# A change to a kernel

A Trainium2 kernel in raw Bass. Each change is traced through the code before it is run; then its result is given, and at the end why.

## The inputs

From the reference program:

~~~python
D_MODEL = 1024
BATCH = 1
SEQ = 1024
DEPTH = 1
D_MIX = D_MODEL
GROUP_WIDTH = D_MIX // 4
BLOCK_Q = 128
SB_HEADS = 4
SB_HEAD_DIM = GROUP_WIDTH // SB_HEADS
DA_HEADS = 4
DA_V_DIM = GROUP_WIDTH // DA_HEADS
DA_QK_DIM = DA_V_DIM // 2
DA_SUBLN_EPS = 1e-5
CONV_WIDTH = 3
RW_HEADS = 4
RW_HEAD_DIM = GROUP_WIDTH // RW_HEADS
RW_DECAY_RANK = 32
RW_A_RANK = 32
RW_GATE_RANK = 64
RW_LN_EPS = 64e-5
REL_BUCKETS = 32
REL_MAX_DIST = 128
N_EXPERTS = 16
N_EXPERT_GROUPS = 4
EXPERTS_PER_GROUP = N_EXPERTS // N_EXPERT_GROUPS
TOP_K = 2
D_EXPERT = 256
LN_EPS = 1e-5
DEEPNORM_ALPHA = (2 * DEPTH) ** 0.25
DEEPNORM_BETA = (8 * DEPTH) ** -0.25
SB_COLS = 3 * GROUP_WIDTH
DA_COLS = 3 * GROUP_WIDTH
SC_COLS = 3 * GROUP_WIDTH
RW_COLS = 3 * GROUP_WIDTH + RW_DECAY_RANK + RW_A_RANK + RW_GATE_RANK
P_IN = SB_COLS + DA_COLS + SC_COLS + RW_COLS
IN_SPLITS = [SB_COLS, SB_COLS + DA_COLS, SB_COLS + DA_COLS + SC_COLS]
kernel_name = 'hybrid_parallel_groups_grouped_moe'
~~~

The reference program's inputs, by name, type and shape:

~~~text
x: float32 [1, 1024, 1024]
w_in: float32 [1, 1024, 3200]
w_out: float32 [1, 1024, 1024]
da_lambda: float32 [1, 4, 32]
da_subln: float32 [1, 64]
sc_conv: float32 [1, 3, 256]
rw_mu: float32 [1, 896]
rw_vecs: float32 [1, 7, 256]
rw_w_up: float32 [1, 32, 256]
rw_a_up: float32 [1, 32, 256]
rw_g_up: float32 [1, 64, 256]
ln_gain: float32 [1, 2, 1024]
ln_bias: float32 [1, 2, 1024]
rel_bias: float32 [32, 4]
router_w: float32 [1024, 16]
router_b: float32 [16]
moe_w_in: float32 [1, 16, 1024, 512]
moe_w_down: float32 [1, 16, 256, 1024]
~~~

## The kernel

This version passes the check below. Parts that the changes do not touch are left out, as marked.

~~~python
import math
from contextlib import ExitStack, nullcontext
import numpy as np
import concourse.bass as bass
from concourse import mybir
F32 = mybir.dt.float32
I32 = mybir.dt.int32
ALU = mybir.AluOpType
ACT = mybir.ActivationFunctionType
AX = mybir.AxisListType
D, T, P = 1024, 1024, 128
KD = D // P
NT = T // P
GW = 256
HD = 64
RW_COLS = 3 * GW + 128
P_IN = 9 * GW + RW_COLS
NE, FE = 16, 256
EPG = 4
ALPHA = 2 ** 0.25
LAM_INIT = 0.8 - 0.6
DECAY = math.exp(-0.5)
NEG = -1e30
BLOCKS = NE + (2 * T - NE) // P
NBP = 32
SB0, DA0, SC0, RW0 = 0, 3 * GW, 6 * GW, 9 * GW
BUCKETS, MAX_DIST = 32, 128
LT5 = 3 * P
RW_SHARE = 3.0
IDENT, SU, UI, SL, ONES, BO, BM, M1, M1T, MB, NEGD, SCANM, NCST = 0, 1, 2, 3, 4, 5, 6, 7, 8, 9, 15, 16, 17
def constants():
    r = np.arange(P)
    row, col = r[:, None], r[None, :]
    c = np.zeros((P, NCST, P), np.float32)
    c[:, IDENT] = row == col
    c[:, SU] = row < col
    c[:, UI] = row <= col
    c[:, SL] = row > col
    c[:, ONES] = 1
    c[:, BO] = row // HD == col // HD
    c[:, BM] = (row // HD == col // HD) / HD
    def level(b):
        return (row // (2 * b) == col // (2 * b)) & (row // b % 2 == 1) & (col // b % 2 == 0)
    c[:, M1] = level(1)
    c[:, M1T] = level(1).T
    for n in range(6):
        c[:, MB + n] = level(2 << n)
    c[:, NEGD] = np.where(row > col, 0.0, NEG)
    c[:, SCANM] = np.broadcast_to(col != 0, (P, P))
    d = 2 * P - 1 - np.arange(LT5)
    n = np.maximum(d, 0)
    nf = np.maximum(n, 1).astype(np.float32)
    big = 16 + (np.log(nf / np.float32(16)) / np.float32(math.log(MAX_DIST / 16)) * np.float32(16)).astype(np.int32)
    bucket = np.where(n < 16, n, np.minimum(big, BUCKETS - 1))
    hot = np.zeros((BUCKETS + 1, LT5), np.float32)
    hot[bucket[d >= 0], np.nonzero(d >= 0)[0]] = 1
    hot[BUCKETS, d < 0] = NEG
    s = np.zeros((P, 64), np.float32)
    s[:, 0:NBP] = np.arange(NBP)
    s[0:32, 32] = -2.0
    s[32:, 32] = -1.0
    s[:, 33], s[:, 34], s[:, 35] = 64e-5, 1e-5, 1.0
    tok = (np.arange(NT)[None, :] * P + r[:, None]).astype(np.int32)
    return {"c_mats": c.reshape(P, NCST * P), "c_hot": hot, "c_small": s, "c_tok": tok}
def layer_kernel(nc, x, w_in, w_out, da_lambda, da_subln, sc_conv, rw_mu, rw_vecs, rw_w_up, rw_a_up, rw_g_up,
                 ln_gain, ln_bias, rel_bias, router_w, router_b, moe_w_in, moe_w_down,
                 c_mats, c_hot, c_small, c_tok, out):
    ctx = ExitStack()
    with ctx:
        ctx.enter_context(nc.allow_non_contiguous_dma("small parameter columns"))
        def sb(name, shape, dt=F32):
            return ctx.enter_context(nc.sbuf_tensor(name, shape, dt))
        def sem(name):
            return ctx.enter_context(nc.semaphore(name))
        bias_d = nc.dram_tensor("bias_d", [4, P * LT5], F32)
        x1_d = nc.dram_tensor("x1_d", [T, D], F32)
        y_d = nc.dram_tensor("y_d", [BLOCKS * P, D], F32)
        slot_d = nc.dram_tensor("slot_d", [NBP * P, 1], I32)
        cst = sb("cst", [P, NCST, P])
        small = sb("small", [P, 64])
        tok = sb("tok", [P, NT], I32)
        mu = sb("mu", [P, 7])
        vecs = sb("vecs", [P, 7, 2])
        conv = sb("conv", [P, 3, 2])
        subg = sb("subg", [P, 1])
        relb = sb("relb", [BUCKETS, 4])
        lp = sb("lp", [P, 4, 32])
        lam = sb("lam", [P, 8])
        low_up = sb("low_up", [P, GW])
        rwr = sb("rwr", [P, KD, NE])
        rbias = sb("rbias", [P, NE])
        dfac = sb("dfac", [P, 2, NT])
        smid = sb("smid", [P, 2, NT])
        stat = sb("stat", [P, 64])
        mixT = sb("mixT", [P, 8, T])
        qk = sb("qk", [P, 8, T])
        vt = sb("vt", [P, NT, 2 * GW])
        mid = sb("mid", [P, 6 * T + 7 * (T + 1)])
        sc = mid[:, 0:6 * T].rearrange("p (j t) -> p j t", j=6)
        rw = mid[:, 6 * T:].rearrange("p (j t) -> p j t", j=7)
        arena = sb("arena", [P, 16 * 1024])
        def region(at, *dims):
            n = 1
            for d in dims:
                n *= d
            v = arena[:, at:at + n]
            if len(dims) == 2:
                return v.rearrange("p (a b) -> p a b", a=dims[0])
            if len(dims) == 3:
                return v.rearrange("p (a b c) -> p a b c", a=dims[0], b=dims[1])
            return v
        def C(i):
            return cst[:, i, :]
        pz = [ctx.enter_context(nc.psum_tensor(f"pz{i}", [P, 1024], F32)) for i in range(2)]
        pb = [ctx.enter_context(nc.psum_tensor(f"pb{i}", [P, 512], F32)) for i in range(4)]
        bank = [pz[0][:, 0:512], pz[0][:, 512:1024], pz[1][:, 0:512], pz[1][:, 512:1024]] + [b[:, :] for b in pb]
        names = """kk_scale ln_done rw_rstd da_rstd mats_in consts zeroed x_turned xT_ready fill_done fill_evac mix_diff mixed low_exp low_ready aux_done aux_evac
            aux_devac conv_u conv_done sq_ready decay_ready decays bonus_ready rwe_done
            bias_up bias_rows bias_evac bias_st bias_far
            x_init rw_init mean_done centred squared var_done rw_out
            sb_z sb_soft sb_log sb_w da_z da_max da_prob da_factor da_scaled da_attn at_t at_wT at_o at_evac
            da_sq da_ms da_done lam_prod lam_exp rw_fill rw_evac rw_copied rw_vevac
            wout_in xr_in op_done op_sum ln_stat ln_norm ln_gain x1_ready x1_st x1_t x1_tev rl_done rl_ev route_exp route_sel cnt_done
            slot_zero slot_sc slot_in gather up_done exp_g gate_step gated h_t h_tev down_done y_ev xg_t xg_tev
            y_zero y_scaled fin_stat fin_norm fin_gain fin_ready out_st gb_in ids_ready vchain achain pchain""".split()
        S = {n: sem(n) for n in names}
        x_in = [sem(f"x_in{i}") for i in range(4)]
        w_arr = [sem(f"w_arr{i}") for i in range(4)]
        wv_in = sem("wv_in")
        t5_in = sem("t5_in")
        wd_in = [sem(f"wd_in{i}") for i in range(2)]
        we_in = [sem(f"we_in{i}") for i in range(2)]
        xg_in = [sem(f"xg_in{i}") for i in range(2)]
        y_st = [sem(f"y_st{i}") for i in range(2)]
        yg_in = [sem(f"yg_in{i}") for i in range(4)]
        block = ctx.enter_context(nc.Block())
        xT = region(0, KD, T)
        wring = region(8192, 4, KD, P)
        xs = region(12288, 4, T)
        wv = region(12288, KD, 512)
        tiles = []
        for s, c in ((6, 768), (2, 256), (3, 384), (0, 0), (1, 128), (4, 512), (5, 640)):
# ... lines 143 to 149 left out
        NTILE, V_AT = len(tiles), 13
        NFILL = 2 * NTILE + NT
        rw_order = [6, 2, 3, 0, 1, 4, 5]
        fills = [("f", t, half) for half in range(2) for t in range(4)]
        def fills_until(t):
            return t + 5 if t < 4 else 2 * t + 2 + (NT if t >= V_AT else 0)
# ... lines 156 to 166 left out
        NCONST = 17
        shared = [("LT", "RP"), ("X", "U"), ("RbT",), ("RkT",), ("XT",), ("AkT", "W", "NG")]
        cbs = [{n: region(h * 3328 + i * 512, 4, P) for i, names_ in enumerate(shared) for n in names_} for h in range(2)]
        for h in range(2):
            cbs[h]["AkV"] = region(h * 3328 + 3072, 4, HD)
        tm = {n: region(6656 + i * 512, 4, P) for i, n in enumerate("abkv")}
        st = rw[:, 6, 1:T + 1].rearrange("p (j n c) -> p j n c", j=2, n=NT)
        KEYS = ["LT", "L", "RbT", "AkT", "RkT", "AkV"]
# ... lines 175 to 185 left out
        NRW = len(rw_fills)
# ... lines 187 to 190 left out
        def da_logits(it, m):
            i = items[it][1]
            c0 = 512 * (it % 2) if i < 4 else 0
            return pz[m][:, c0:c0 + (i + 1) * P]
        items = [("sb", i, hh) for i in range(NT) for hh in range(4)] + [("da", i, hh) for i in range(NT) for hh in range(4)]
        NI, NSB = len(items), len(items) // 2
# ... lines 197 to 200 left out
        def evacuator(g):
            return "act" if rw_fills[g][2] in ("Ta", "Tb", "Tk", "Tv", "AkV", "U", "Y") else "dve"
        evacs = {e: [sum(evacuator(f) == e for f in range(g + 1)) for g in range(NRW)] for e in ("act", "dve")}
        def rw_operands(g):
            m, h, key = rw_fills[g]
            lev = int(key[-1]) if key[-1].isdigit() else 0
            need = {"AkV": "AkT", "U": "XT5", "RP": "U", "NG": "U", "S0": "NG", "S1": "S0", "Y": "S0"}.get(key)
            if key[0] == "W":
                need = f"X{lev - 1}" if lev else "LT"
            elif key[0] == "X":
                need = f"W{lev}"
            return max(g - 2, at[m, h, need] if need else 0)
        def parts(it):
            return 1 + items[it][1] // 4
        def make_plan():
            lanes = {}
            HOP = 0.4
            def add(eng, step, cost, *deps):
                lanes.setdefault((eng, step[0]), []).append((step, cost, [d for d in deps if d]))
            def vec(n):
                return 0.06 + n / 960
            def sca(n):
                return 0.2 + n / 1200
# ... lines 224 to 292 left out
            counted = ("z", "s", "t", "v")
            work = {r: sum(c for (e, k), q in lanes.items() if e == "pe" and k in (("rw",) if r else counted) for _, c, _ in q) for r in (True, False)}
            spent = {True: 0.0, False: 0.0}
            done, free = {}, {e: 0.0 for e in ("pe", "dve", "act", "pool", "sp")}
# ... lines 297 to 300 left out
            while len(done) < sum(map(len, lanes.values())):
# ... lines 302 to 312 left out
                key, eng, kind = best
                step, cost, _ = lanes[eng, kind][head[eng, kind]]
                head[eng, kind] += 1
                free[eng] = done[step] = key[0] + cost
                plan[eng].append(step)
                if eng == "pe" and kind in ("rw",) + counted:
                    spent[kind == "rw"] += cost
            return plan
        plan = make_plan()
        wout = mid[:, 0:8192].rearrange("p (k n) -> p k n", k=KD)
        x1T = mid[:, 8192:9216].rearrange("p (k t) -> p k t", k=KD)
        rms_sq, rms_dev = (mid[:, 9216 + 256 * k:9472 + 256 * k].rearrange("p (j t) -> p j t", j=2) for k in range(2))
        rms_bank = bank[7][:, 0:256]
        x1 = region(0, NT, T)
        gb = qk[:, 0:4, :]
        rt = region(8192, 768)
        rt2 = region(8960, 480)
        rl = region(9440, NT, NE)
        we = [mid[:, i * 6144:(i + 1) * 6144] for i in range(2)]
        weu = [w[:, 0:4096].rearrange("p (k n) -> p k n", k=KD) for w in we]
        wed = [w[:, 4096:6144].rearrange("p (k n) -> p k n", k=2) for w in we]
        xg = [mixT[:, i, :] for i in range(2)]
        xgT = [mixT[:, 2 + i, :].rearrange("p (k t) -> p k t", k=KD) for i in range(2)]
        yb = [mixT[:, 4 + i, :] for i in range(2)]
        hb = [mixT[:, 6, i * 512:i * 512 + 256] for i in range(2)]
        eb = [mixT[:, 6, i * 512 + 256:i * 512 + 512] for i in range(2)]
        hTb = [mixT[:, 7, i * 256:(i + 1) * 256].rearrange("p (k t) -> p k t", k=2) for i in range(2)]
        slots = sb("slots", [P, 2, NT], I32)
        gates = sb("gates", [P, 2, NT])
        ids = sb("ids", [P, NBP], I32)
        slot_tok = sb("slot_tok", [P, NBP], I32)
        def used_blocks(eng):
            return eng.value_load(ids[0:1, NBP - 1:NBP], min_val=NE, max_val=BLOCKS)
        def when_used(eng, used, b):
            return eng.If(used > b) if b >= NE else nullcontext()
        def sum_bufs(i):
            return mixT[:, 2 * (i % 4), :], mixT[:, 2 * (i % 4) + 1, :]
        def fin_stat(i):
            return [stat[:, 48 + 4 * (i % 4) + k:49 + 4 * (i % 4) + k] for k in range(4)]
        @block.sync
        def _(sp):
            const = S["consts"]
            sp.dma_start(cst[:, :, :], c_mats.rearrange("p (i c) -> p i c", c=P)).then_inc(S["mats_in"], 16)
            def load_w(t):
                if t >= 4:
                    sp.wait_ge(S["fill_done"], fills_until(t - 4))
                c0 = tiles[t][0]
                sp.dma_start(wring[:, t % 4], w_in[0, :, c0:c0 + P].rearrange("(k p) c -> p k c", p=P)).then_inc(w_arr[t % 4], 16)
            for i in range(NT):
# ... lines 362 to 364 left out
                if i % 2:
                    load_w(i // 2)
            sp.dma_start(small[:, :], c_small).then_inc(const, 16)
            sp.dma_start(tok[:, :], c_tok).then_inc(const, 16)
            sp.dma_start(mu[:, :], rw_mu.rearrange("o (j p) -> p (o j)", p=P)).then_inc(const, 16)
            sp.dma_start(hot, c_hot).then_inc(const, 16)
# ... lines 371 to 386 left out
            for t in range(4, NTILE):
                if t == 6:
                    sp.wait_ge(S["zeroed"], 1)
                    zeros = vt[:, 0:2, :].rearrange("p a n -> p (a n)").unsqueeze(1).to_broadcast([P, BLOCKS - NE, D])
                    sp.dma_start(y_d[NE * P:, :].rearrange("(b p) n -> p b n", p=P), zeros).then_inc(S["y_zero"], 16)
# ... lines 392 to 397 left out
            for h in range(4):
                src = bass.AP(bias_d, h * P * LT5 + P - 1, [[LT5 - 1, P], [1, 2 * P]])
                sp.dma_start(t5[:, h, :], src).then_inc(t5_in, 16)
            sp.wait_ge(S["sb_z"], NSB)
# ... lines 402 to 410 left out
            def load_up(b, e):
                if b >= 2:
                    sp.wait_ge(S["up_done"], b - 1)
                sp.dma_start(weu[b % 2], moe_w_in[0, bass.ds(e, 1), :, :].rearrange("o (k p) n -> p (o k) n", p=P)).then_inc(we_in[b % 2], 16)
            def load_down(b, e):
                if b >= 2:
                    sp.wait_ge(S["down_done"], b - 1)
                sp.dma_start(wed[b % 2], moe_w_down[0, bass.ds(e, 1), :, :].rearrange("o (k p) n -> p (o k) n", p=P)).then_inc(wd_in[b % 2], 16)
            def store_y(b):
                sp.wait_ge(S["y_ev"], 2 * (b + 1))
                sp.dma_start(y_d[b * P:(b + 1) * P, :], yb[b % 2]).then_inc(y_st[b % 2], 16)
            sp.wait_ge(S["op_done"], 2 * NT)
# ... lines 423 to 426 left out
            for b in range(1, BLOCKS):
                with when_used(sp, used, b):
                    e = sp.value_load(ids[0:1, b:b + 1], min_val=0, max_val=NE - 1)
                    load_up(b, e)
                    load_down(b, e)
                if b >= 2:
                    with when_used(sp, used, b - 2):
                        store_y(b - 2)
            for b in (BLOCKS - 2, BLOCKS - 1):
                with when_used(sp, used, b):
                    store_y(b)
            for i in range(NT):
                sp.wait_ge(S["fin_ready"], i + 1)
                sp.dma_start(out[0, i * P:(i + 1) * P, :], x1[:, i, :]).then_inc(S["out_st"], 16)
            sp.wait_ge(S["out_st"], 16 * NT)
        @block.gpsimd
        def _(pool):
            pool.memset(rw[:, :, 0:1], 0.0)
            pool.memset(vt[:, 0:2, :], 0.0)
            pool.memset(ids[:, :], 0).then_inc(S["zeroed"], 1)
            pool.wait_ge(S["zeroed"], 1)
            pool.dma_start(slot_d[:, :].rearrange("(b p) o -> p (b o)", p=P), ids[:, :]).then_inc(S["slot_zero"], 16)
            for m, s in enumerate(rw_order):
                pool.wait_ge(S["fill_evac"], fills_until(m))
                if m >= 4:
                    pool.wait_ge(S["mixed"], m - 3)
                pool.tensor_tensor(mixT[:, m % 4, :], rw[:, s, 0:T], rw[:, s, 1:T + 1], ALU.subtract).then_inc(S["mix_diff"], 1)
            pool.wait_ge(S["fill_evac"], 26)
            for j in range(2):
                pool.tensor_tensor(sc[:, 2 + j, :], sc[:, 2 + j, :], sc[:, 4 + j, :], ALU.mult).then_inc(S["conv_u"], 1)
            for step, n in plan["pool"]:
                if step == "init":
                    m, h = n // 2, n % 2
                    pool.wait_ge(S["rw_evac"], evacs["dve"][at[m, h, "L"]])
                    idb = C(IDENT).unsqueeze(1).to_broadcast([P, 4, P])
                    cb = cbs[h]
                    pool.tensor_tensor(cb["X"], cb["X"], idb, ALU.add)
                    pool.tensor_tensor(cb["XT"], cb["LT"], C(M1T).unsqueeze(1).to_broadcast([P, 4, P]), ALU.mult).then_inc(S["pchain"], 1)
                    pool.wait_ge(S["pchain"], n + 1)
                    pool.tensor_tensor(cb["XT"], cb["XT"], idb, ALU.add).then_inc(S["rw_init"], 1)
                else:
                    pool.wait_ge(S["ln_gain"], n + 1)
                    pool.tensor_tensor(x1[:, n, :], x1[:, n, :], gb[:, 1, :], ALU.add).then_inc(S["x1_ready"], 1)
            pool.wait_ge(S["ids_ready"], 1)
            pool.wait_ge(S["slot_zero"], 16)
            for i in range(NT):
                for s in range(2):
                    pool.indirect_dma_start(slot_d[:, :], bass.IndirectOffsetOnAxis(ap=slots[:, s, i:i + 1], axis=0),
                                            tok[:, i:i + 1], None).then_inc(S["slot_sc"], 16)
            pool.wait_ge(S["slot_sc"], 16 * 2 * NT)
            pool.dma_start(slot_tok[:, :], slot_d[:, :].rearrange("(b p) o -> p (b o)", p=P)).then_inc(S["slot_in"], 16)
            pool.wait_ge(S["slot_in"], 16)
            pool.wait_ge(S["x1_st"], 16 * NT)
            used = used_blocks(pool)
            for b in range(BLOCKS):
                with when_used(pool, used, b):
                    if b >= 2:
                        pool.wait_ge(S["xg_t"], b - 1)
                    pool.indirect_dma_start(xg[b % 2], None, x1_d[:, :],
                                            bass.IndirectOffsetOnAxis(ap=slot_tok[:, b:b + 1], axis=0)).then_inc(xg_in[b % 2], 16)
            for b in range(NE - 2, BLOCKS):
                with when_used(pool, used, b):
                    pool.wait_ge(y_st[b % 2], 16 * (b // 2 + 1))
            def token_rows(i):
                if i >= 4:
                    pool.wait_ge(S["fin_stat"], i - 3)
                for s in range(2):
                    pool.indirect_dma_start(sum_bufs(i)[s], None, y_d[:, :],
                                            bass.IndirectOffsetOnAxis(ap=slots[:, s, i:i + 1], axis=0)).then_inc(yg_in[i % 4], 16)
            for i in range(4):
                token_rows(i)
            for i in range(NT):
                if i + 4 < NT:
                    token_rows(i + 4)
                pool.wait_ge(S["fin_gain"], i + 1)
                pool.tensor_tensor(x1[:, i, :], x1[:, i, :], gb[:, 3, :], ALU.add).then_inc(S["fin_ready"], 1)
        @block.scalar
        def _(act):
            nc.scalar.preload_act_table_set("natural_log_exp_and_others")
            A = nc.scalar.activation
            def evac(n):
# ... lines 508 to 510 left out
                if kind == "v":
                    if t == 0:
                        act.wait_ge(S["y_zero"], 16)
                    A(vt[:, t, :], src, ACT.Copy).then_inc(S["fill_evac"], 1)
                else:
                    if t == V_AT and half == 0:
                        act.wait_ge(S["bias_st"], 16)
                    if n == NFILL - 8:
                        act.wait_ge(S["rwe_done"], 1)
                    A(tiles[t][1][:, half * 512:(half + 1) * 512], src, ACT.Copy, scale=tiles[t][2]).then_inc(S["fill_evac"], 1)
# ... lines 521 to 552 left out
            def soft(it):
                n, p = (items[it][1] + 1) * P, it % 2
                act.wait_ge(S["sb_z"], it + 1)
                if it >= 2:
                    act.wait_ge(S["sb_log"], it - 1)
                A(bufE[p][:, 0:n], pz[p][:, 0:n], ACT.Abs).then_inc(S["achain"], 1)
                links[0] += 2
                act.wait_ge(S["achain"], links[0] - 1)
                A(bufE[p][:, 0:n], bufE[p][:, 0:n], ACT.Exp, scale=-1.0).then_inc(S["achain"], 1)
                act.wait_ge(S["achain"], links[0])
                A(bufE[p][:, 0:n], bufE[p][:, 0:n], ACT.Ln, bias=1.0).then_inc(S["sb_soft"], 1)
            def probs(it, m):
                _, i, _ = items[it]
                n, p = (i + 1) * P, it % 2
                act.wait_ge(S["da_max"], 2 * (it - NSB) + m + 1)
                act.wait_ge(S["at_t"], turn_at[it - 1])
                A((bufS, bufE)[m][p][:, 0:n], da_logits(it, m), ACT.Exp, bias=stat[:, 16 + 4 * p + m:17 + 4 * p + m],
                  accum_out=stat[:, 18 + 4 * p + m:19 + 4 * p + m]).then_inc(S["da_prob"], 1)
            def turned_act(it, part):
                i, p = items[it][1], it % 2
                act.wait_ge(S["at_t"], turn_at[it] + part + 1)
                if it >= 2:
                    act.wait_ge(S["at_o"], it - 1)
                k0, k1 = 4 * part, min(i + 1, 4 * part + 4)
                A(bufT[p][:, k0:k1, :], bank[4][:, 0:(k1 - k0) * P].rearrange("p (k t) -> p k t", t=P), ACT.Copy).then_inc(S["at_wT"], 1)
# ... lines 578 to 593 left out
            def norm_part(buf, q):
                return buf[:, q // 2, q % 2 * 512:(q % 2 + 1) * 512]
            def normalise(i, stat_sem, norm_sem):
                mean, var, minus, rstd = fin_stat(i)
                act.wait_ge(stat_sem, i + 1)
                A(rstd, var, ACT.Ln, bias=small[:, 34:35]).then_inc(S["achain"], 1)
                act.wait_ge(S["achain"], links[0] + 1)
                A(rstd, rstd, ACT.Exp, scale=-0.5).then_inc(S["achain"], 1)
                act.wait_ge(S["achain"], links[0] + 2)
                A(var, minus, ACT.Copy, scale=rstd).then_inc(S["achain"], 1)
                links[0] += 3
                act.wait_ge(S["achain"], links[0])
                A(x1[:, i, :], x1[:, i, :], ACT.Identity, bias=var, scale=rstd).then_inc(norm_sem, 1)
            for step, *which in plan["act"]:
# ... lines 608 to 620 left out
                elif step == "le":
                    q, = which
                    act.wait_ge(S["var_done"], q + 1)
                    A(norm_part(S2, q), bank[7], ACT.Ln, bias=small[:, 33:34]).then_inc(S["rw_vevac"], 1)
                    act.wait_ge(S["rw_vevac"], q + 1)
                    A(norm_part(S2, q), norm_part(S2, q), ACT.Exp, scale=-0.5).then_inc(S["rw_rstd"], 1)
# ... lines 627 to 633 left out
                elif step == "dr":
                    i, = which
                    act.wait_ge(S["da_ms"], i + 1)
                    if i >= 1:
                        act.wait_ge(S["da_done"], i)
                    A(rms_dev, rms_bank.rearrange("p (j t) -> p j t", j=2), ACT.Ln, bias=small[:, 34:35]).then_inc(S["achain"], 1)
                    links[0] += 1
                    act.wait_ge(S["achain"], links[0])
# ... lines 642 to 665 left out
            def xg_copy(b):
                act.wait_ge(S["xg_t"], b + 1)
                if b >= 2:
                    act.wait_ge(S["up_done"], b - 1)
                for c in range(2):
                    a = A(xgT[b % 2][:, 4 * c:4 * c + 4, :], bank[c].rearrange("p (k t) -> p k t", t=P), ACT.Copy)
                a.then_inc(S["xg_tev"], 1)
            def gate_exp(b):
                act.wait_ge(S["up_done"], b + 1)
                A(eb[b % 2], bank[4 + b % 2][:, 0:FE], ACT.Exp, scale=-1.0).then_inc(S["exp_g"], 1)
            act.wait_ge(S["ids_ready"], 1)
            used = used_blocks(act)
            xg_copy(0)
            for b in range(BLOCKS):
# ... lines 680 to 684 left out
                with when_used(act, used, b):
                    act.wait_ge(S["h_t"], b + 1)
                    A(hTb[b % 2], bank[6][:, 0:FE].rearrange("p (k t) -> p k t", t=P), ACT.Copy).then_inc(S["h_tev"], 1)
                    act.wait_ge(S["down_done"], b + 1)
                    if b >= 2:
                        act.wait_ge(y_st[b % 2], 16 * (b // 2))
                    A(yb[b % 2][:, 0:512], bank[2], ACT.Copy).then_inc(S["y_ev"], 1)
            def scale_rows(i):
                act.wait_ge(yg_in[i % 4], 32 * (i // 4 + 1))
                ya, _ = sum_bufs(i)
                A(ya, ya, ACT.Copy, scale=gates[:, 0, i:i + 1]).then_inc(S["y_scaled"], 1)
# ... lines 696 to 701 left out
        def _(v):
            V = nc.vector
            chain = [0]
            def link(ins):
                chain[0] += 1
                ins.then_inc(S["vchain"], 1)
                v.wait_ge(S["vchain"], chain[0])
            TT, TS, STT = V.tensor_tensor, V.tensor_scalar, V.scalar_tensor_tensor
            def sigmoid(a):
                link(TS(a, a, 1.0, None, ALU.add))
                return V.reciprocal(a, a)
# ... lines 713 to 717 left out
            link(V.memset(bias_l, 1.0))
            V.tensor_copy(bias_l[0:BUCKETS], relb[:, :].unsqueeze(2).to_broadcast([BUCKETS, 4, P])).then_inc(S["bias_up"], 1)
            link(TT(lp[:, 0:3:2, :], lp[:, 0:3:2, :], lp[:, 1:4:2, :], ALU.mult))
            V.tensor_reduce(lam[:, 0:2], lp[:, 0:3:2, :], AX.X, ALU.add).then_inc(S["lam_prod"], 1)
            v.wait_ge(S["lam_exp"], 1)
            link(TT(lam[:, 4:5], lam[:, 3:4], lam[:, 2:3], ALU.subtract))
# ... lines 724 to 728 left out
            for h in range(4):
                v.wait_ge(S["bias_rows"], h + 1)
                V.tensor_copy(stat[:, 8 + h:9 + h], bank[h][:, 0:1]).then_inc(S["bias_far"], 1)
                v.wait_ge(S["bias_far"], h + 1)
                TS(brows[:, h, :], bank[h][:, 0:LT5], stat[:, 8 + h:9 + h], None, ALU.subtract).then_inc(S["bias_evac"], 1)
            for m, s in enumerate(rw_order):
                v.wait_ge(S["mix_diff"], m + 1)
                STT(rw[:, s, 1:T + 1], mixT[:, m % 4, :], mu[:, s:s + 1], rw[:, s, 1:T + 1], ALU.mult, ALU.add).then_inc(S["mixed"], 1)
            v.wait_ge(S["low_exp"], 1)
            for lo, hi in ((0, 32), (64, 128)):
                last = sigmoid(rw[lo:hi, 6, 1:T + 1])
            link(last)
            TS(rw[0:32, 6, 1:T + 1], rw[0:32, 6, 1:T + 1], 2.0, -1.0, ALU.mult, ALU.add).then_inc(S["low_ready"], 1)
            v.wait_ge(S["aux_evac"], 4)
            link(sigmoid(M01))
# ... lines 744 to 770 left out
            for q in range(4):
                j, half = q // 2, q % 2
                v.wait_ge(S["aux_done"], 12 + q + 1)
                TS(S2[:, j, half * 512:(half + 1) * 512], bank[q], 1e-24, None, ALU.max).then_inc(S["aux_devac"], 1)
            v.wait_ge(S["kk_scale"], 1)
            link(TT(S1, S1, S2, ALU.mult))
# ... lines 777 to 798 left out
            def bc(i):
                return C(i).unsqueeze(1).to_broadcast([P, 4, P])
            def rw_ev(g):
# ... lines 802 to 806 left out
                if key == "LT":
                    TT(b["LT"], src, bc(SU), ALU.mult).then_inc(done, 1)
                elif key == "L":
                    TT(b["X"], src, bc(M1), ALU.mult).then_inc(done, 1)
                elif key in ("RbT", "AkT", "RkT"):
                    TT(b[key], src, bc(SU if key == "AkT" else UI), ALU.mult).then_inc(done, 1)
                elif key[0] == "W":
                    TT(b["W"], src, bc(MB + int(key[1])), ALU.mult).then_inc(done, 1)
                elif key[0] == "X":
                    if key == "X0":
# ... lines 817 to 824 left out
                elif key == "NG":
                    for n2 in range(2):
                        d = dfac[lo:hi, :, 2 * m + n2:2 * m + n2 + 1].to_broadcast([HD, 2, HD])
                        TT(b["NG"][lo:hi, 2 * n2:2 * n2 + 2, 0:HD], src[lo:hi, 2 * n2:2 * n2 + 2, 0:HD], d, ALU.mult)
                    TT(b["NG"][lo:hi, :, HD:P], src[lo:hi, :, HD:P], C(IDENT)[lo:hi, lo:hi].unsqueeze(1).to_broadcast([HD, 4, HD]), ALU.add).then_inc(done, 1)
                else:
                    n2 = int(key[1])
# ... lines 832 to 837 left out
            def centre(q):
                v_ = rV[:, q // 2, q % 2 * 512:(q % 2 + 1) * 512]
                v.wait_ge(S["mean_done"], q + 1)
                TT(v_, v_, bank[6], ALU.subtract).then_inc(S["centred"], 1)
            def rw_finish(q):
                j, h_ = q // 2, slice(q % 2 * 512, (q % 2 + 1) * 512)
                v_ = rV[:, j, h_]
                v.wait_ge(S["rw_rstd"], q + 1)
                link(TT(v_, v_, S2[:, j, h_], ALU.mult))
                link(TS(v_, v_, vecs[:, 5, j:j + 1], vecs[:, 6, j:j + 1], ALU.mult, ALU.add))
                link(TT(v_, v_, S3[:, j, h_], ALU.add))
                TT(M67[:, j, h_], v_, M67[:, j, h_], ALU.mult).then_inc(S["rw_out"], 1)
            def stick(it, step):
# ... lines 851 to 861 left out
                else:
                    link(TT(bufS[p][:, 0:n], pz[p][:, 0:n], bufE[p][:, 0:n], ALU.subtract))
                    TT(bufS[p][:, q0:n], bufS[p][:, q0:n], C(NEGD), ALU.add).then_inc(S["sb_log"], 1)
            def logits(it, m):
                _, i, hh = items[it]
                n, p = (i + 1) * P, it % 2
                near = min(n, 2 * P)
                z = da_logits(it, m)
                if it == NSB and m == 0:
                    v.wait_ge(t5_in, 64)
                v.wait_ge(S["da_z"], 2 * (it - NSB) + m + 1)
                link(TT(z[:, n - near:n], z[:, n - near:n], t5[:, hh, 2 * P - near:2 * P], ALU.add))
                V.tensor_reduce(stat[:, 16 + 4 * p + m:17 + 4 * p + m], z, AX.X, ALU.max, negate=True).then_inc(S["da_max"], 1)
            def combine(it, step):
                _, i, hh = items[it]
                n, p = (i + 1) * P, it % 2
                r = stat[:, 40 + 4 * p:44 + 4 * p]
                if step == "c1":
                    v.wait_ge(S["da_prob"], 2 * (it - NSB) + 2)
                    link(V.reciprocal(r[:, 0:2], stat[:, 18 + 4 * p:20 + 4 * p]))
                    TT(r[:, 2:3], r[:, 1:2], lam[:, 4:5], ALU.mult).then_inc(S["da_factor"], 1)
                else:
                    v.wait_ge(S["da_scaled"], it - NSB + 1)
                    STT(bufS[p][:, 0:n], bufE[p][:, 0:n], r[:, 2:3], bufS[p][:, 0:n], ALU.mult, ALU.add).then_inc(S["da_attn"], 1)
            link(V.memset(st[:, :, 0, :], 0.0))
            def gain(i, l, norm_sem, done):
                v.wait_ge(norm_sem, i + 1)
                TT(x1[:, i, :], x1[:, i, :], gb[:, 2 * l, :], ALU.mult).then_inc(done, 1)
            def row_stats(i, done):
                bn = stat[:, 0:12].rearrange("p (c k) -> p c k", k=6)
                for c in range(2):
                    last = V.bn_stats(bn[:, c, :], x1[:, i, c * 512:(c + 1) * 512])
                link(last)
                mean, _, minus, _ = fin_stat(i)
                link(V.bn_aggr(stat[:, 48 + 4 * (i % 4):50 + 4 * (i % 4)], bn))
                TS(minus, mean, -1.0, None, ALU.mult).then_inc(done, 1)
            for step, *which in plan["dve"]:
                if step == "rwe":
# ... lines 900 to 917 left out
                elif step == "sum":
# ... lines 919 to 922 left out
                    h_ = slice(c * 512, (c + 1) * 512)
                    STT(x1[:, i, h_], x1[:, i, h_], ALPHA, bank[6 + c], ALU.mult, ALU.add).then_inc(S["op_sum"], 1)
                elif step == "st":
                    i, = which
# ... lines 927 to 940 left out
            def r3(n):
                return rt[:, n * 128:(n + 1) * 128].rearrange("p (i e) -> p i e", i=NT)
# ... lines 943 to 958 left out
            def ranks(val, rank, n):
                for j in range(EPG):
                    last = V.memset(rank[:, :, j], float(EPG - 1 - j))
                link(last)
                for a in range(EPG):
                    for b in range(a + 1, EPG):
                        link(TT(cmp_[:, 0:n], val[:, :, a], val[:, :, b], ALU.is_ge))
                        TT(rank[:, :, b], rank[:, :, b], cmp_[:, 0:n], ALU.add)
                        link(TT(rank[:, :, a], rank[:, :, a], cmp_[:, 0:n], ALU.subtract))
            rk4 = rk.rearrange("p i (g j) -> p (i g) j", j=EPG)
            ranks(s4, rk4, 32)
            ranks(gs.rearrange("p (i g) -> p i g", g=EPG), grk.rearrange("p (i g) -> p i g", g=EPG), NT)
            link(TS(rk, rk, 2.0, None, ALU.is_lt))
            link(TS(grk, grk, 1.0, None, ALU.is_lt))
            TT(rk4, rk4, grk.unsqueeze(2).to_broadcast([P, 32, EPG]), ALU.mult).then_inc(S["route_sel"], 1)
            v.wait_ge(S["route_sel"], 1)
            link(TT(cmb, aff, rk, ALU.mult))
            den = rt2[:, 320:328]
            link(V.tensor_reduce(den, cmb, AX.X, ALU.add))
            link(V.reciprocal(den, den))
            v.wait_ge(S["cnt_done"], 1)
            tot = bank[1][:, 0:128].rearrange("p (i e) -> p i e", i=NT)
            toff = tmp
            link(V.memset(toff[:, 0, :], 0.0))
            for i in range(NT - 1):
                link(TT(toff[:, i + 1, :], toff[:, i, :], tot[:, i, :], ALU.add))
            cnt, nb, ends, starts = (rt2[:, 336 + 16 * k:352 + 16 * k] for k in range(4))
            link(TT(cnt, toff[:, NT - 1, :], tot[:, NT - 1, :], ALU.add))
            link(V.memset(nb, 1.0))
            for j in range(1, NT):
                link(STT(nb, cnt, float(P * j), nb, ALU.is_gt, ALU.add))
            link(V.tensor_tensor_scan(ends, cst[:, ONES, 0:NE], nb, 0.0, ALU.mult, ALU.add))
            link(TT(starts, ends, nb, ALU.subtract))
            link(TS(starts, starts, float(P), 1.0, ALU.mult, ALU.add))
            link(TT(pos, toff, bank[0][:, 0:128].rearrange("p (i e) -> p i e", i=NT), ALU.add))
            link(TT(pos, pos, starts.unsqueeze(1).to_broadcast([P, NT, NE]), ALU.add))
            link(TT(pos, pos, rk, ALU.mult))
            hi, lo = rt2[:, 400:408], rt2[:, 408:416]
            V.tensor_reduce(hi, pos, AX.X, ALU.max)
            link(V.tensor_reduce(lo, pos, AX.X, ALU.add))
            link(TT(lo, lo, hi, ALU.subtract))
            for s, w in enumerate((hi, lo)):
                link(TT(tmp, pos, w.unsqueeze(2).to_broadcast([P, NT, NE]), ALU.is_equal))
                link(TT(tmp, tmp, cmb, ALU.mult))
                link(V.tensor_reduce(gates[:, s, :], tmp, AX.X, ALU.add))
                link(TT(gates[:, s, :], gates[:, s, :], den, ALU.mult))
                link(TS(w, w, -1.0, None, ALU.add))
                V.tensor_copy(slots[:, s, :], w)
            eh = mixT[:, 7, 0:NBP * NE].rearrange("p (b e) -> p b e", b=NBP)
            v.wait_ge(S["op_done"], 2 * NT)
            link(TT(eh, small[:, 0:NBP].unsqueeze(2).to_broadcast([P, NBP, NE]), ends.unsqueeze(1).to_broadcast([P, NBP, NE]), ALU.is_ge))
            ef = rt2[:, 416:448]
            link(V.tensor_reduce(ef, eh, AX.X, ALU.add))
            link(TS(ef, ef, float(NE - 1), None, ALU.min))
            link(V.tensor_copy(ef[:, NBP - 1:NBP], ends[:, NE - 1:NE]))
            v.wait_ge(S["slot_zero"], 16)
            V.tensor_copy(ids[:, :], ef).then_inc(S["ids_ready"], 1)
            def gated(b):
                v.wait_ge(S["exp_g"], b + 1)
                g, e, h = bank[4 + b % 2], eb[b % 2], hb[b % 2]
                if b >= 2:
                    v.wait_ge(S["h_t"], b - 1)
                TS(e, e, 1.0, None, ALU.add).then_inc(S["gate_step"], 1)
                v.wait_ge(S["gate_step"], 3 * b + 1)
                V.reciprocal(e, e).then_inc(S["gate_step"], 1)
                v.wait_ge(S["gate_step"], 3 * b + 2)
                TT(e, e, g[:, 0:FE], ALU.mult).then_inc(S["gate_step"], 1)
                v.wait_ge(S["gate_step"], 3 * b + 3)
                TT(h, e, g[:, FE:2 * FE], ALU.mult).then_inc(S["gated"], 1)
            v.wait_ge(S["ids_ready"], 1)
            used = used_blocks(v)
            gated(0)
            for b in range(BLOCKS):
                if b + 1 < BLOCKS:
                    with when_used(v, used, b + 1):
                        gated(b + 1)
                with when_used(v, used, b):
                    v.wait_ge(S["down_done"], b + 1)
                    if b >= 2:
                        v.wait_ge(y_st[b % 2], 16 * (b // 2))
                    V.tensor_copy(yb[b % 2][:, 512:1024], bank[3]).then_inc(S["y_ev"], 1)
            for i in range(NT):
                v.wait_ge(S["y_scaled"], i + 1)
                ya, yb2 = sum_bufs(i)
                s = x1[:, i, :]
                link(STT(ya, yb2, gates[:, 1, i:i + 1], ya, ALU.mult, ALU.add))
                link(STT(s, s, ALPHA, ya, ALU.mult, ALU.add))
                row_stats(i, S["fin_stat"])
                if i >= 1:
# ... lines 1048 to 1050 left out
        def _(pe):
            MM = nc.tensor.matmul
            def turn(o, i):
                return nc.tensor.transpose(o, i, C(IDENT))
            pe.wait_ge(S["mats_in"], 16)
            def turn_x(n):
                i, c = n // 2, n % 2
                if c == 0:
                    pe.wait_ge(x_in[i % 4], 16 * (i // 4 + 1))
                if n >= 4:
                    pe.wait_ge(S["xT_ready"], n - 3)
                for k in range(4):
                    last = turn(bank[n % 4][:, k * P:(k + 1) * P], xs[:, i % 4, (4 * c + k) * P:(4 * c + k + 1) * P])
                last.then_inc(S["x_turned"], 1)
# ... lines 1065 to 1169 left out
            def rw_means(q):
                if q == 0:
                    pe.wait_ge(S["rw_evac"], evacs["dve"][NRW - 1])
                    pe.wait_ge(S["rw_copied"], evacs["act"][NRW - 1])
                else:
                    pe.wait_ge(S["centred"], q)
                MM(bank[6], C(BM), rV[:, q // 2, q % 2 * 512:(q % 2 + 1) * 512], start=True, stop=True).then_inc(S["mean_done"], 1)
            def rw_variances(q):
                pe.wait_ge(S["squared"], q + 1)
                if q >= 1:
                    pe.wait_ge(S["rw_vevac"], q)
                MM(bank[7], C(BM), S1[:, q // 2, q % 2 * 512:(q % 2 + 1) * 512], start=True, stop=True).then_inc(S["var_done"], 1)
            def sb_scores(it):
                _, i, hh = items[it]
                h, j, n, p = hh % 2, hh // 2, (i + 1) * P, it % 2
                if it >= 2:
                    pe.wait_ge(S["sb_log"], it - 1)
                lo = HD * h
                for c in range(0, n, 512):
                    e = min(n, c + 512)
                    last = MM(pz[p][:, c:e], qk[lo:lo + HD, j, i * P:(i + 1) * P], qk[lo:lo + HD, 2 + j, c:e], start=True, stop=True)
                last.then_inc(S["sb_z"], 1)
# ... lines 1192 to 1217 left out
            def values(it, part):
                kind, i, hh = items[it]
                h, p = hh % 2, it % 2
                lo, v0 = HD * h, (GW if kind == "da" else 0) + hh * HD
                pe.wait_ge(S["at_wT"], turn_at[it] + part + 1)
                if part == 0 and it >= 2:
                    pe.wait_ge(S["at_evac"], it - 1)
                for k in range(4 * part, min(i + 1, 4 * part + 4)):
                    last = MM(bank[5][lo:lo + HD, (it % 4) * P:(it % 4 + 1) * P], vt[:, k, v0:v0 + HD], bufT[p][:, k, :], start=k == 0, stop=k == i)
                if part == i // 4:
                    last.then_inc(S["at_o"], 1)
            def mean_squares(i):
                pe.wait_ge(S["da_sq"], i + 1)
                if i >= 1:
                    pe.wait_ge(S["da_rstd"], i)
                if i >= 2:
                    pe.wait_ge(S["op_sum"], 2 * i - 2)
                MM(rms_bank, C(BM), mid[:, 9216:9472], start=True, stop=True).then_inc(S["da_ms"], 1)
            def project(i, c, part):
                if part == 0:
                    if i == 0 and c == 0:
                        pe.wait_ge(S["wout_in"], 16)
                        pe.wait_ge(S["centred"], 4)
# ... lines 1241 to 1249 left out
            def turn_x1(i):
                pe.wait_ge(S["x1_ready"], i + 1)
                pe.wait_ge(S["at_evac"], NI)
                if i >= 1:
                    pe.wait_ge(S["x1_tev"], i)
                for k in range(KD):
                    last = turn(bank[4 + k // 4][:, (k % 4) * P:(k % 4 + 1) * P], x1[:, i, k * P:(k + 1) * P])
                last.then_inc(S["x1_t"], 1)
            def router(i):
                pe.wait_ge(S["x1_tev"], i + 1)
                if i >= 1:
                    pe.wait_ge(S["rl_ev"], i)
                for k in range(KD):
                    last = MM(bank[0][:, 0:NE], x1T[:, k, :], rwr[:, k, :], start=k == 0, stop=k == KD - 1)
                last.then_inc(S["rl_done"], 1)
            steps = {"rw": rw_pe, "mn": rw_means, "vr": rw_variances, "z": sb_scores, "s": da_scores, "t": turn_weights, "v": values,
                     "dm": mean_squares, "pj": project, "ro": turn_x1, "rm": router}
            for step, *which in plan["pe"]:
                steps[step](*which)
            pe.wait_ge(S["route_sel"], 1)
            selm = rt[:, 256:384]
            pe.wait_ge(S["rl_ev"], NT)
            MM(bank[0][:, 0:128], C(SU), selm, start=True, stop=True)
            MM(bank[1][:, 0:128], C(ONES), selm, start=True, stop=True).then_inc(S["cnt_done"], 1)
            def gather_turn(b):
                pe.wait_ge(xg_in[b % 2], 16 * (b // 2 + 1))
                if b >= 1:
                    pe.wait_ge(S["xg_tev"], b)
                for k in range(KD):
                    last = turn(bank[k // 4][:, (k % 4) * P:(k % 4 + 1) * P], xg[b % 2][:, k * P:(k + 1) * P])
                last.then_inc(S["xg_t"], 1)
            def up(b):
                pe.wait_ge(S["xg_tev"], b + 1)
                pe.wait_ge(we_in[b % 2], 16 * (b // 2 + 1))
                if b >= 2:
                    pe.wait_ge(S["gated"], b - 1)
                for k in range(KD):
                    last = MM(bank[4 + b % 2], xgT[b % 2][:, k, :], weu[b % 2][:, k, :], start=k == 0, stop=k == KD - 1)
                last.then_inc(S["up_done"], 1)
            def down(b):
                pe.wait_ge(S["gated"], b + 1)
                if b >= 1:
                    pe.wait_ge(S["h_tev"], b)
                for k in range(2):
                    last = turn(bank[6][:, k * P:(k + 1) * P], hb[b % 2][:, k * P:(k + 1) * P])
                last.then_inc(S["h_t"], 1)
                pe.wait_ge(S["h_tev"], b + 1)
                pe.wait_ge(wd_in[b % 2], 16 * (b // 2 + 1))
                if b >= 1:
                    pe.wait_ge(S["y_ev"], 2 * b)
                for c in range(2):
                    for k in range(2):
                        last = MM(bank[2 + c], hTb[b % 2][:, k, :], wed[b % 2][:, k, c * 512:(c + 1) * 512], start=k == 0, stop=k == 1)
                last.then_inc(S["down_done"], 1)
            pe.wait_ge(S["ids_ready"], 1)
            used = used_blocks(pe)
# ... lines 1306 to 1314 left out
_INS = ['x', 'w_in', 'w_out', 'da_lambda', 'da_subln', 'sc_conv', 'rw_mu', 'rw_vecs', 'rw_w_up', 'rw_a_up', 'rw_g_up',
        'ln_gain', 'ln_bias', 'rel_bias', 'router_w', 'router_b', 'moe_w_in', 'moe_w_down']
def kernel(**inputs):
# ... lines 1318 to 1320 left out
    arrays, args = {}, []
    values = {n: np.ascontiguousarray(inputs[n]) for n in _INS}
    values.update(constants())
    for name, a in values.items():
        arrays[f"in_{name}"] = a
        args.append(nc.dram_tensor(f"in_{name}", a.shape, mybir.dt.from_np(a.dtype), kind="ExternalInput").ap())
    args.append(nc.dram_tensor("out_0", (1, T, D), F32, kind="ExternalOutput").ap())
# ... lines 1328 to 1331 left out
~~~

## The check

Each version is built for the chip and then run in the instruction-level simulator with its race detector on. The run must end, and the outputs must be finite and agree with the reference within bounds. A version can fail by a data race, a semaphore race, a deadlock, NaN or inf, wrong values, a read of memory that it has not written, or a refusal by the build. The simulator fills memory that was never written with NaN and refuses most reads of bytes that still belong to an earlier tile.

## Change 1, to the kernel above

~~~diff
--- before.py
+++ after.py
@@ -27,7 +27,7 @@
 BUCKETS, MAX_DIST = 32, 128
 LT5 = 3 * P
 RW_SHARE = 3.0
-IDENT, SU, UI, SL, ONES, BO, BM, M1, M1T, MB, NEGD, SCANM, NCST = 0, 1, 2, 3, 4, 5, 6, 7, 8, 9, 15, 16, 17
+IDENT, SU, UI, SL, ONES, BO, BM, M1, M1T, MB, NEGD, IOTA, NCST = 0, 1, 2, 3, 4, 5, 6, 7, 8, 9, 15, 16, 17
 def constants():
     r = np.arange(P)
     row, col = r[:, None], r[None, :]
@@ -46,7 +46,7 @@
     for n in range(6):
         c[:, MB + n] = level(2 << n)
     c[:, NEGD] = np.where(row > col, 0.0, NEG)
-    c[:, SCANM] = np.broadcast_to(col != 0, (P, P))
+    c[:, IOTA] = np.broadcast_to(col, (P, P))
     d = 2 * P - 1 - np.arange(LT5)
     n = np.maximum(d, 0)
     nf = np.maximum(n, 1).astype(np.float32)
@@ -75,7 +75,6 @@
         bias_d = nc.dram_tensor("bias_d", [4, P * LT5], F32)
         x1_d = nc.dram_tensor("x1_d", [T, D], F32)
         y_d = nc.dram_tensor("y_d", [BLOCKS * P, D], F32)
-        slot_d = nc.dram_tensor("slot_d", [NBP * P, 1], I32)
         cst = sb("cst", [P, NCST, P])
         small = sb("small", [P, 64])
         tok = sb("tok", [P, NT], I32)
@@ -121,7 +120,7 @@
             sb_z sb_soft sb_log sb_w da_z da_max da_prob da_factor da_scaled da_attn at_t at_wT at_o at_evac
             da_sq da_ms da_done lam_prod lam_exp rw_fill rw_evac rw_copied rw_vevac
             wout_in xr_in op_done op_sum ln_stat ln_norm ln_gain x1_ready x1_st x1_t x1_tev rl_done rl_ev route_exp route_sel cnt_done
-            slot_zero slot_sc slot_in gather up_done exp_g gate_step gated h_t h_tev down_done y_ev xg_t xg_tev
+            slot_hot slot_sum up_done exp_g gate_step gated h_t h_tev down_done y_ev xg_t xg_tev
             y_zero y_scaled fin_stat fin_norm fin_gain fin_ready out_st gb_in ids_ready vchain achain pchain""".split()
         S = {n: sem(n) for n in names}
         x_in = [sem(f"x_in{i}") for i in range(4)]
@@ -328,6 +327,8 @@
         rt = region(8192, 768)
         rt2 = region(8960, 480)
         rl = region(9440, NT, NE)
+        place_hot = region(10240, 2 * NT, P).rearrange("p (s i) c -> p s i c", s=2)
+        blk_hot = region(12288, 2 * NT, NBP).rearrange("p (s i) b -> p s i b", s=2)
         we = [mid[:, i * 6144:(i + 1) * 6144] for i in range(2)]
         weu = [w[:, 0:4096].rearrange("p (k n) -> p k n", k=KD) for w in we]
         wed = [w[:, 4096:6144].rearrange("p (k n) -> p k n", k=2) for w in we]
@@ -442,10 +443,7 @@
         @block.gpsimd
         def _(pool):
             pool.memset(rw[:, :, 0:1], 0.0)
-            pool.memset(vt[:, 0:2, :], 0.0)
-            pool.memset(ids[:, :], 0).then_inc(S["zeroed"], 1)
-            pool.wait_ge(S["zeroed"], 1)
-            pool.dma_start(slot_d[:, :].rearrange("(b p) o -> p (b o)", p=P), ids[:, :]).then_inc(S["slot_zero"], 16)
+            pool.memset(vt[:, 0:2, :], 0.0).then_inc(S["zeroed"], 1)
             for m, s in enumerate(rw_order):
                 pool.wait_ge(S["fill_evac"], fills_until(m))
                 if m >= 4:
@@ -468,14 +466,6 @@
                     pool.wait_ge(S["ln_gain"], n + 1)
                     pool.tensor_tensor(x1[:, n, :], x1[:, n, :], gb[:, 1, :], ALU.add).then_inc(S["x1_ready"], 1)
             pool.wait_ge(S["ids_ready"], 1)
-            pool.wait_ge(S["slot_zero"], 16)
-            for i in range(NT):
-                for s in range(2):
-                    pool.indirect_dma_start(slot_d[:, :], bass.IndirectOffsetOnAxis(ap=slots[:, s, i:i + 1], axis=0),
-                                            tok[:, i:i + 1], None).then_inc(S["slot_sc"], 16)
-            pool.wait_ge(S["slot_sc"], 16 * 2 * NT)
-            pool.dma_start(slot_tok[:, :], slot_d[:, :].rearrange("(b p) o -> p (b o)", p=P)).then_inc(S["slot_in"], 16)
-            pool.wait_ge(S["slot_in"], 16)
             pool.wait_ge(S["x1_st"], 16 * NT)
             used = used_blocks(pool)
             for b in range(BLOCKS):
@@ -997,6 +987,8 @@
             V.tensor_reduce(hi, pos, AX.X, ALU.max)
             link(V.tensor_reduce(lo, pos, AX.X, ALU.add))
             link(TT(lo, lo, hi, ALU.subtract))
+            place, blk = (rt2[:, 448 + 16 * k:464 + 16 * k] for k in range(2))
+            tokf = rt2[:, 288:296]
             for s, w in enumerate((hi, lo)):
                 link(TT(tmp, pos, w.unsqueeze(2).to_broadcast([P, NT, NE]), ALU.is_equal))
                 link(TT(tmp, tmp, cmb, ALU.mult))
@@ -1004,6 +996,18 @@
                 link(TT(gates[:, s, :], gates[:, s, :], den, ALU.mult))
                 link(TS(w, w, -1.0, None, ALU.add))
                 V.tensor_copy(slots[:, s, :], w)
+            both = rt2[:, 400:416]
+            link(TS(blk, both, 1.0 / P, None, ALU.mult))
+            starts_before = blk_hot.rearrange("p s i b -> p (s i) b")
+            link(TT(starts_before, blk.unsqueeze(2).to_broadcast([P, 2 * NT, NBP]), small[:, 0:NBP].unsqueeze(1).to_broadcast([P, 2 * NT, NBP]), ALU.is_ge))
+            link(V.tensor_reduce(blk, starts_before, AX.X, ALU.add))
+            link(TS(blk, blk, -1.0, None, ALU.add))
+            link(STT(place, blk, -float(P), both, ALU.mult, ALU.add))
+            link(V.tensor_copy(tokf, tok[:, :]))
+            for s in range(2):
+                TT(place_hot[:, s], C(IOTA).unsqueeze(1).to_broadcast([P, NT, P]), place[:, s * NT:(s + 1) * NT].unsqueeze(2).to_broadcast([P, NT, P]), ALU.is_equal)
+                link(TT(blk_hot[:, s], small[:, 0:NBP].unsqueeze(1).to_broadcast([P, NT, NBP]), blk[:, s * NT:(s + 1) * NT].unsqueeze(2).to_broadcast([P, NT, NBP]), ALU.is_equal))
+                TT(blk_hot[:, s], blk_hot[:, s], tokf.unsqueeze(2).to_broadcast([P, NT, NBP]), ALU.mult).then_inc(S["slot_hot"], 1)
             eh = mixT[:, 7, 0:NBP * NE].rearrange("p (b e) -> p b e", b=NBP)
             v.wait_ge(S["op_done"], 2 * NT)
             link(TT(eh, small[:, 0:NBP].unsqueeze(2).to_broadcast([P, NBP, NE]), ends.unsqueeze(1).to_broadcast([P, NBP, NE]), ALU.is_ge))
@@ -1011,7 +1015,8 @@
             link(V.tensor_reduce(ef, eh, AX.X, ALU.add))
             link(TS(ef, ef, float(NE - 1), None, ALU.min))
             link(V.tensor_copy(ef[:, NBP - 1:NBP], ends[:, NE - 1:NE]))
-            v.wait_ge(S["slot_zero"], 16)
+            v.wait_ge(S["slot_sum"], 1)
+            V.tensor_copy(slot_tok[:, :], bank[2][:, 0:NBP])
             V.tensor_copy(ids[:, :], ef).then_inc(S["ids_ready"], 1)
             def gated(b):
                 v.wait_ge(S["exp_g"], b + 1)
@@ -1271,6 +1276,11 @@
             pe.wait_ge(S["rl_ev"], NT)
             MM(bank[0][:, 0:128], C(SU), selm, start=True, stop=True)
             MM(bank[1][:, 0:128], C(ONES), selm, start=True, stop=True).then_inc(S["cnt_done"], 1)
+            for s in range(2):
+                pe.wait_ge(S["slot_hot"], s + 1)
+                for i in range(NT):
+                    last = MM(bank[2][:, 0:NBP], place_hot[:, s, i, :], blk_hot[:, s, i, :], start=s == 0 and i == 0, stop=s == 1 and i == NT - 1)
+            last.then_inc(S["slot_sum"], 1)
             def gather_turn(b):
                 pe.wait_ge(xg_in[b % 2], 16 * (b // 2 + 1))
                 if b >= 1:
~~~

### Trace

1. The diff, in order.
   - Constant index 16 is renamed from SCANM to IOTA. Its content changes from `col != 0` to `col`.
   - DRAM `slot_d` goes.
   - Semaphores `slot_zero slot_sc slot_in gather` go, and `slot_hot slot_sum` come.
   - New arena views: `place_hot` at 10240 and `blk_hot` at 12288.
   - Pool loses the `ids` memset, the wait on `zeroed` and the zeroing DMA of `slot_d`. The `vt` memset now carries the `zeroed` increment.
   - Pool loses the 16 scatter DMAs, the read-back and their three waits.
   - DVE gains `place`, `blk`, `tokf` in `rt2`, two one-hot builds and two `slot_hot` increments.
   - DVE's `slot_zero` wait becomes a `slot_sum` wait plus a copy of bank[2] to `slot_tok`.
   - PE gains 16 matmuls into bank[2][:, 0:32] and one `slot_sum` increment.

2. SCANM: is it still used anywhere? No printed line names it. Lines 777-798 and others are left out, so a use there cannot be judged. The printed scan uses `cst[:, ONES, 0:NE]`. Nothing printed fails here.

3. Arena space: 16384 floats. `place_hot` takes 2·8·128 = 2048, so 10240..12288. `blk_hot` takes 16·32 = 512, so 12288..12800. `x1` ends at 8192, `rt` at 8960, `rt2` at 9440 and `rl` at 9568, so these do not overlap. Attention buffers may have lain at those addresses. DVE writes the one-hots only after `v.wait_ge(S["cnt_done"], 1)`, which PE raises after its whole plan, including `pe.wait_ge(S["at_evac"], NI)` in `turn_x1`. All attention items are over by then.

4. `rt2` slices: `place` is 448:464 and `blk` 464:480, exactly inside 480. `den` 320:328, counts 336:400, `hi`/`lo` 400:416 and `ef` 416:448 stay clear. `tokf` 288:296 and the names defined in lines 943-958 cannot be compared fully. `den`, the counts, `hi`/`lo`, `place` and `blk` are clear of it.

5. Arithmetic. Take slot 300 (0-based, after `TS(w, w, -1.0)`). `blk` = 2.34375, and `is_ge` against 0..31 is true for 0, 1, 2, so the sum is 3, and minus 1 gives 2. `place` = 2·(-128)+300 = 44. Slot 0 gives 1-1 = 0 and place 0. Slot 3967 gives 30 and 127. `both` covers `hi` then `lo`, matching s = 0 and s = 1. The scaling by 1/128 is exact. Shapes are [P,16,32] for the comparison and [P,8,128] and [P,8,32] for the one-hots.

6. Matmul: `lhsT.T @ rhs` contracts over token partitions. Output [place, block] sums the token number where both match, which is what slot_d read back as `p (b o)` gave. An unused slot sums to 0, as the old zeroing gave. Start is set only at s=0, i=0 and stop at s=1, i=7, with no other group in bank[2] between. Token numbers up to 1023 convert to I32 exactly.

7. DVE order before PE reads: `place_hot[:, s]` is unlinked, but the following `link` waits on a later DVE instruction, and `slot_hot` rises on a later one still. The VectorE queue is strict FIFO. At s=1 the writes go to other columns than PE reads for s=0. The blk_hot read-modify-write comes after its link.

8. Bank[2] neighbours: earlier readers of pz[1] are attention steps, closed by `at_evac` as in step 3. DVE's copy of bank[2] follows `slot_sum`. The next PE write there is in `down`, behind `pe.wait_ge(S["ids_ready"], 1)`, which rises on the DVE instruction after the copy. No bank collision.

9. Deadlock? DVE raises `slot_hot` to 1 and 2 before its waits on `op_done` and `slot_sum`. PE needs nothing else for `slot_sum`. No cycle.

10. The gather: Pool reads `slot_tok` after `ids_ready`, and the `slot_tok` copy stands just before on DVE's FIFO. The `mixT` rows it overwrites were last read by the projections, covered by DVE's `op_done` wait before `ids_ready`. `ids` needs no zeroing now, since the copy from `ef` writes all 32 columns on all partitions.

11. Removed waits at Pool's start. Before, the order was `pool.memset(rw[:, :, 0:1], 0.0)`, `memset(vt)`, `memset(ids).then_inc(zeroed)`, `pool.wait_ge(S["zeroed"], 1)`. That wait covered the DMA, and also put every later Pool instruction behind completion of the `rw` memset. Who orders it now?

12. Now: memset `rw` column 0 of all seven rows (no increment), memset `vt` with increment, then m=0: `pool.wait_ge(S["fill_evac"], fills_until(0))`, a wait for 5. Then `tensor_tensor(mixT[:, 0, :], rw[:, 6, 0:T], rw[:, 6, 1:T + 1], ...)` reads rw[:, 6, 0], one of the bytes just memset.

13. Does `fill_evac` >= 5 imply the memset is complete? The first five fills are f0..f3 half 0 and f0 half 1, evacuated by ACT. The printed ties to `zeroed` are sp's wait at t == 6 and ACT's `y_zero` wait for the v evacuation with t == 0. V fills come at V_AT = 13, and tile 6 belongs to fills after the tenth. Neither precedes the fifth evacuation. m=1, 2 and 3 wait for 6, 7 and 8, also earlier. Lines of evac are partly left out, but nothing printed links ACT to the Pool memset that early.

14. Is program order on Pool enough? The Trainium skill's GPSIMD page says completion gates only what waits on the semaphore and does not hold back the next Pool instruction. Its explicit stale case is a different core's partitions, whereas here each core reads partitions it wrote itself, so the silicon danger is less clear. The kernel, however, treats same-engine read-after-write as needing a wait everywhere: Pool puts `pool.wait_ge(S["pchain"], n + 1)` between two same-partition instructions on `XT`, ACT has `achain` and DVE `link`. Under a detector that asks for such waits, this read is unordered with the memset from the first trip.

15. Weighing. The new routing arithmetic, regions, banks and handshakes hold. The one fault visible is the dropped `zeroed` wait on Pool, leaving rw column 0's memset and the m=0 subtract with no semaphore between them. It would be met early, well before routing. The values would probably still be right. The expected failure is a reported race on `rw`, with doubt over whether the detector accepts Pool program order and over a hidden use of SCANM.

Verdict before the run: it fails with a data race (chance of passing: 24 in 100).

### Result

The version failed with a data race.

~~~text
RaceCondition: Single-core race (core 0)
READ(mid) without proper synchronization with prior op WRITE(mid) which is Pool instruction #5, but this READ is only synchronized with Pool instructions through #4.
Prior Instruction I-1000 :  PL Memset out=[dt.float32@mid_set+6144:[[13319, 128], [1025, 7]]] mode=Const constant=0 
Current Instruction I-1003 :  PL TensorTensor wait:S[fill_evac]>=5 out=[dt.float32@mixT_set:[[8192, 128], [1, 1024]]] in=[dt.float32@mid_set+12294:[[13319, 128], [1, 1024]], dt.float32@mid_set+12295:[[13319, 128], [1, 1024]]] op=AluOpType.subtract  update:S[mix_diff]++1
~~~

## Trying a fix

Steps 11 to 14 found it. WRITE(mid) is Pool #5, the memset at 6144, step 1025; the READ's 12294 is 6144 + 6·1025, its column 0 of row 6. `fill_evac` >= 5 covers Pool only through #4. Pool must wait on `zeroed` before the subtracts.

~~~diff
--- before.py
+++ after.py
@@ -445,4 +445,5 @@
             pool.memset(rw[:, :, 0:1], 0.0)
             pool.memset(vt[:, 0:2, :], 0.0).then_inc(S["zeroed"], 1)
+            pool.wait_ge(S["zeroed"], 1)
             for m, s in enumerate(rw_order):
                 pool.wait_ge(S["fill_evac"], fills_until(m))
~~~

The kernel before the change had this wait, on an increment two instructions after the `rw` memset; here it is one after, and all seven subtracts follow it. The wait needs only Pool's own memset, so it cannot deadlock. What remains open is the routing behind it, which the failed run never reached: `tokf` against left-out `rt2` names, and the order of `tok` before DVE. The printed handshakes there hold. Chance of passing: 85 in 100.

The patched version passed the check.

The run confirms the cause and, within the simulator, the rest of change 1, routing included; the patched version was not run on a chip. The patch cures the reported race: the wait is a real order between the `rw` memset and the subtracts. It puts back one wait that change 1 removed and keeps the rest of the change. Because the increment sits on the `vt` memset, the first subtract also waits for that memset, whose bytes it does not read.

## Why change 1 failed

After change 1 no wait before the first subtract covered the memset's completion, and the checker does not count Pool's program order alone between these two instructions. The wait that change 1 removed with its DMA used to supply that order for all later Pool work.

On a chip, memset and subtract both start at partition 0, so each Q7 core reads only partitions it wrote itself. The Trainium skill's page "GPSIMD Engine Reference" says a core starts the next instruction once it finishes its share, and names stale reads only across cores. Harm is therefore unlikely and the objection is the checker's; not run on a chip.

The trace in hindsight. The forecast was right. Steps 11 to 13 decided it: the dropped wait had covered more than its DMA, and the wait for five evacuations has no printed link to the memset. Step 2 rested on left-out lines, and so did step 4 in part, for the names in `rt2`, and step 13 in part, for evac. Step 8 is wrong that the earlier readers of pz[1] are attention steps: DVE also reads `bank[h]` for the bias rows and `bank[q]` for `S2`, and banks 2 and 3 are pz[1]. Those reads come before `slot_hot` on DVE's own queue, so they do not upset the step's conclusion. Step 14's "everywhere" was drawn from printed lines only. The result settles step 14's doubt: the checker does not accept Pool's program order between these two instructions. The patched version passes with the rest of change 1 unchanged, which settles step 2's doubt about SCANM and supports steps 3 to 10 in the simulator.

To carry over. When a change removes a wait, list the later accesses that relied on it, on that engine or through its signals. For each, find another order that covers the completion of the earlier access, directly or through a chain of semaphores; between this Pool memset and the later Pool read of its bytes, the checker did not take program order as one.
